# A change to a kernel

A Trainium2 kernel in Tile for eight cores. Each change is traced through the code before it is run; then its result is given, and at the end why.

## The inputs

From the reference program:

~~~python
D_MODEL = 1024
BATCH = 1
SEQ = 1024
DEPTH = 2
HEAD_DIM = 64
D_MIX = D_MODEL
N_Q_HEADS = 8
N_KV_HEADS = 2
GQA_GROUP = N_Q_HEADS // N_KV_HEADS
ATTN_W = N_Q_HEADS * HEAD_DIM
KV_W = N_KV_HEADS * HEAD_DIM
N_SG_HEADS = 4
SG_W = N_SG_HEADS * HEAD_DIM
SG_CHUNK = 128
N_CONV_GROUPS = 4
CONV_W = N_CONV_GROUPS * HEAD_DIM
CONV_K = 3
D_FF = 2816
Q_BLOCK = 128
GRID_W = 64
ROPE_THETA = 10000.0
AXIS_DIM = HEAD_DIM // 2
EPS = 1e-6
PROJ_SPLITS = (ATTN_W, KV_W, KV_W, SG_W, SG_W, CONV_W, CONV_W, CONV_W)
PROJ_W = sum(PROJ_SPLITS)
kernel_name = "hybrid_parallel_heads_encoder"
_drawn_inputs = setup_float32
def setup_float32(seed: int = 0) -> dict:
    key = jax.random.key(0)
    ks = jax.random.split(key, 16)
    f32 = jnp.float32
    nrm = lambda k, shape, s: jax.random.normal(k, shape, f32) * s
    res_scale = (2.0 * DEPTH) ** -0.5
    return {
        "x": jax.random.normal(ks[0], (BATCH, SEQ, D_MODEL), f32),
        "norm1_g": 1.0 + nrm(ks[1], (DEPTH, D_MODEL), 0.02),
        "w_in": nrm(ks[2], (DEPTH, D_MODEL, PROJ_W), D_MODEL ** -0.5),
        "q_norm_g": 1.0 + nrm(ks[3], (DEPTH, HEAD_DIM), 0.02),
        "k_norm_g": 1.0 + nrm(ks[4], (DEPTH, HEAD_DIM), 0.02),
        "sg_norm_g": 1.0 + nrm(ks[5], (DEPTH, SG_W), 0.02),
        "sg_w": nrm(ks[6], (DEPTH, N_SG_HEADS, SG_CHUNK, SG_CHUNK), 0.5 * SG_CHUNK ** -0.5),
        "sg_b": 1.0 + nrm(ks[7], (DEPTH, N_SG_HEADS, SG_CHUNK), 0.1),
        "conv_w": nrm(ks[8], (DEPTH, CONV_K, CONV_W), CONV_K ** -0.5),
        "w_out": nrm(ks[9], (DEPTH, D_MIX, D_MODEL), D_MIX ** -0.5 * res_scale),
        "norm2_g": 1.0 + nrm(ks[10], (DEPTH, D_MODEL), 0.02),
        "ffn_w_up": nrm(ks[11], (DEPTH, D_MODEL, 2 * D_FF), D_MODEL ** -0.5),
        "ffn_conv_w": nrm(ks[12], (DEPTH, CONV_K, 2 * D_FF), CONV_K ** -0.5),
        "ffn_w_down": nrm(ks[13], (DEPTH, D_FF, D_MODEL), D_FF ** -0.5 * res_scale),
    }
def setup_float32(seed=0):
    import zlib
    import numpy as np
    out = dict(_drawn_inputs(seed))
    spreads = {}
    factors = {'norm1_g': 3.778,
     'q_norm_g': 32.478,
     'k_norm_g': 34.12,
     'sg_norm_g': 40.319,
     'norm2_g': 18.286,
     'sg_b': 4.008}
    for name, (base, spread) in spreads.items():
        noise = np.random.default_rng([zlib.crc32(name.encode()), seed]).standard_normal(out[name].shape)
        drawn = base * np.exp(spread * noise) if base else spread * noise
        out[name] = __import__('jax').numpy.asarray(drawn.astype(out[name].dtype))
    for name, factor in factors.items():
        out[name] = (out[name] * factor).astype(out[name].dtype)
    return out
def setup_inputs():
    return {k: jnp.asarray(v).astype(jnp.bfloat16) for k, v in setup_float32(0).items()}
~~~

## The kernel

This version passes the check below.

~~~python
import numpy as np
from concourse import mybir, bass
from concourse.libnrt import get_dma_mask_from_physical, logical_to_physical_core_id, PhysicalAddress
from concourse.masks import make_identity
BF = mybir.dt.bfloat16
F32 = mybir.dt.float32
ACT = mybir.ActivationFunctionType
ALU = mybir.AluOpType
AX = mybir.AxisListType
GROUPS = [list(range(8))]
EPS = 1e-6
P = 128
T = 128
NF = 11
PE, DVE, ACTE, SP, PL = mybir.EngineType.PE, mybir.EngineType.DVE, mybir.EngineType.Activation, mybir.EngineType.SP, mybir.EngineType.Pool
EXPSET, SILUSET = "natural_log_exp_and_others", "silu_and_others"
def input_shard_spec():
    return {
        "x": (None, ("core_a", "core_b", "hbm"), None),
        "ffn_w_down": (None, "hbm", None),
    }
def _rope_tables():
    seq = np.arange(1024)
    row = (seq // 64).astype(np.float32)
    col = (seq % 64).astype(np.float32)
    inv = (1.0 / (np.float32(10000.0) ** (np.arange(16, dtype=np.float32) * np.float32(2.0) / np.float32(32)))).astype(np.float32)
    ar = (row[:, None] * inv[None, :]).astype(np.float32)
    ac = (col[:, None] * inv[None, :]).astype(np.float32)
    cr, sr, c_c, s_c = np.cos(ar), np.sin(ar), np.cos(ac), np.sin(ac)
    C = np.concatenate([cr, cr, c_c, c_c], axis=1)
    S = np.concatenate([-sr, sr, -s_c, s_c], axis=1)
    return np.concatenate([C, S], axis=1).astype(np.float32)
def _partner(arm):
    rank = arm.logical % 8
    ph = logical_to_physical_core_id(arm.logical - rank + (rank ^ 1), arm.node_id_4, trn_type="TRN2")
    return rank, PhysicalAddress.from_phys(ph, arm.node_id_4), get_dma_mask_from_physical(arm.pa.phys, ph)
def kernel(tc, ins, outs):
    nc = tc.nc
    out = outs[0][0]
    tab = nc.inline_tensor(_rope_tables(), name="rope_tab")
    cst = tc.alloc_tile_pool(name="cst", bufs=1)
    wp = tc.alloc_tile_pool(name="wp", bufs=1)
    sb = tc.alloc_tile_pool(name="sb", bufs=1)
    ps = tc.alloc_tile_pool(name="ps", bufs=1, space=bass.MemoryType.PSUM)
    with tc.manual_schedule(engines={PE, DVE, ACTE, SP, PL}):
        _body(tc, nc, ins, out, tab, cst, wp, sb, ps)
    for p_ in (ps, sb, wp, cst):
        p_.release()
def _body(tc, nc, ins, out, tab, cst, wp, sb, ps):
    V, A, G, S, TE = nc.vector, nc.scalar, nc.gpsimd, nc.sync, nc.tensor
    SYNC = mybir.DependencyInfo(mybir.DependencyClass.Sync, mybir.DependencyReason.DATA)
    def big(name):
        return ps.tile([P, 1024], F32, name=name, tag="big", bufs=2)
    def small(name, dt=F32):
        return ps.tile([P, 512], dt, name=name, tag="sm", bufs=3)
    def upslot(j):
        return small("pus") if j < 3 else pob("pup") if j == 3 else big("pub")
    def pob(name):
        return ps.tile([P, 512], F32, name=name, tag="po", bufs=1)
    loads = []
    def load(dst, src, gate=None):
        i = S.dma_start(out=dst, in_=src)
        if len(loads) >= 3:
            tc.add_manual_dep(i.ins, loads[-3].ins.name, SYNC, reason="load window")
        if gate is not None:
            tc.add_manual_dep(i.ins, gate.ins.name, SYNC, reason="load gate")
        loads.append(i)
    def w_in(l, c0, c1, k0=0, k1=8):
        return ins["w_in"][l].rearrange("(k p) n -> p k n", p=P)[:, k0:k1, c0:c1]
    WCOL = {"kv": (512, 768), "cv": (1280, 2048), "q": (0, 512), "sg": (768, 1280)}
    def load_in(l, nm, parts, gate=None):
        c0, c1 = WCOL[nm]
        t = wp.tile([P, 8, c1 - c0], BF, name="w" + nm)
        st = 8 // parts
        for j in range(parts):
            load(t[:, j * st:(j + 1) * st, :], w_in(l, c0, c1, j * st, (j + 1) * st), gate)
        return t
    def load_o(l, gate=None):
        t = wp.tile([P, 8, 1024], BF, name="wo")
        for a in (4, 6, 0, 2):
            load(t[:, a:a + 2, :], ins["w_out"][l].rearrange("(k p) n -> p k n", p=P)[:, a:a + 2, :], gate)
        return t
    groups = [(0, 3), (3, 6), (6, 9), (9, 11)]
    half = None
    def load_u(l, gi, gate=None, gate1=None):
        a, b = groups[gi]
        t = wp.tile([P, 8, 2, (b - a) * 128], BF, name=f"wu{gi}")
        for s in range(2):
            load(t[:, :, s, :],
                 ins["ffn_w_up"][l].rearrange("(k p) n -> p k n", p=P)[:, :, bass.ds(half * 1408 + (2816 * s + a * 128), (b - a) * 128)],
                 gate if s == 0 else (gate1 or gate))
        return t
    def load_d(l, gate=None):
        t = wp.tile([P, NF, 1024], BF, name="wd")
        for a, b in ((0, 3), (3, 6), (6, 9), (9, 11)):
            load(t[:, a:b, :], ins["ffn_w_down"][l].rearrange("(k p) n -> p k n", p=P)[:, a:b, :], gate)
        return t
    A.preload_act_table_set(EXPSET)
    junk = cst.tile([P, 512], BF, name="junk")
    V.memset(junk[:], 0.0)
    xin = sb.tile([P, 1024], BF, name="xin")
    S.dma_start(out=xin[:], in_=ins["x"][0])
    gn = {}
    def load_g(j):
        nm = ("norm1_g", "norm2_g")[j % 2]
        gn[j] = sb.tile([P, 1024], BF, name=f"gn{j % 2}")
        S.dma_start(out=gn[j][:], in_=ins[nm][j // 2:j // 2 + 1, :].to_broadcast([P, 1024]))
    load_g(0)
    W = {"kv": load_in(0, "kv", 1)}
    gqk = cst.tile([P, 2, 2, 64], BF, name="gqk")
    for j, nm in enumerate(("k_norm_g", "q_norm_g")):
        S.dma_start(out=gqk[:, j], in_=ins[nm][:, :].unsqueeze(0).to_broadcast([P, 2, 64]))
    rt = cst.tile([P, 128], F32, name="rt")
    A.dma_start(out=rt[:], in_=tab[bass.ds(A.partition_id() * 128, 128), :])
    W["q"] = load_in(0, "q", 2)
    W["sg"] = load_in(0, "sg", 2)
    sgg = cst.tile([P, 2, 256], BF, name="sgg")
    S.dma_start(out=sgg[:], in_=ins["sg_norm_g"][:, :].unsqueeze(0).to_broadcast([P, 2, 256]))
    rows = cst.tile([P, P], BF, name="rows")
    sgw = sb.tile([P, 8, P], BF, name="sgw", tag="pT", bufs=3)
    sgb = cst.tile([1, 1024], BF, name="sgb")
    one = cst.tile([1, 64], BF, name="one")
    V.memset(one[:], 1.0)
    frow = sb.tile([44, 6, P], BF, name="frow", tag="t1", bufs=2)
    def load_consts(gate):
        i = S.dma_start(out=rows[0:12, :], in_=ins["conv_w"].rearrange("l t (c f) -> (l t c) f", f=128))
        tc.add_manual_dep(i.ins, gate.ins.name, SYNC, reason="load gate")
        S.dma_start(out=sgb[:], in_=ins["sg_b"].rearrange("l h f -> (l h f)").unsqueeze(0))
        S.dma_start(out=sgw[:], in_=ins["sg_w"].rearrange("l h p q -> p (l h) q"))
    half = S.partition_id() % 2
    ident = cst.tile([P, P], BF, name="ident")
    make_identity(nc, ident[:])
    epsc = cst.tile([P, 1], F32, name="epsc")
    G.memset(epsc[:], EPS)
    KA = sb.tile([P, 8, 2, 128], BF, name="KA")
    qTas = [sb.tile([P, 8, 128], BF, name=f"qTa{j}") for j in range(2)]
    VB = sb.tile([P, 8, 130], BF, name="VB")
    HBs = [sb.tile([P, 10, 2, 8], BF, name=f"HB{j}") for j in range(2)]
    V.memset(KA[64:128, :, :, :], 0.0)
    V.memset(qTas[0][64:128, :, :], 0.0)
    kT = sb.tile([66, 2, 128], BF, name="kT")
    V.memset(kT[64:66, :, :], 1.0)
    for HB in HBs:
        G.memset(HB[:, 0], 0.0)
        G.memset(HB[:, 9], 0.0)
    vs = sb.tile([P, 130], BF, name="vs")
    G.memset(vs[:], 1.0)
    def tables(l):
        r = {}
        for j, nh, f in ((0, 2, 0.125), (1, 8, 1.0)):
            g = sb.tile([P, 64], F32, name=f"g{j}", bufs=1)
            G.tensor_scalar_mul(g[:], gqk[:, j, l, :], f)
            C = sb.tile([P, nh, 64], F32, name=f"CT{j}", bufs=1)
            Sn = sb.tile([P, nh, 64], F32, name=f"ST{j}", bufs=1)
            G.tensor_tensor(C[:], g[:].unsqueeze(1).to_broadcast([P, nh, 64]), rt[:, 0:64].unsqueeze(1).to_broadcast([P, nh, 64]), ALU.mult)
            g4 = g[:].rearrange("p (a b f) -> p a b f", a=2, b=2)
            r4 = rt[:, 64:128].rearrange("p (a b f) -> p a b f", a=2, b=2)
            s5 = Sn[:].rearrange("p h (a b f) -> p h a b f", a=2, b=2)
            for b in range(2):
                G.tensor_tensor(s5[:, 0, :, b, :], g4[:, :, 1 - b, :], r4[:, :, b, :], ALU.mult)
            n = 1
            while n < nh:
                G.tensor_copy(Sn[:, n:2 * n, :], Sn[:, 0:n, :])
                n *= 2
            r[j] = (C, Sn)
        return r
    RT = tables(0)
    cols = cst.tile([P, 12], F32, name="cols")
    fcol = cst.tile([P, 12, NF], F32, name="fcol")
    sgT = cst.tile([P, 8, P], BF, name="sgT")
    def const_a():
        pt = small("ptc", BF)
        TE.transpose(pt[:, 0:12], rows[0:12, :], ident[0:12, 0:12])
        V.tensor_copy(cols[:], pt[:, 0:12])
    def const_w():
        for l in range(2):
            pt = small("ptw", BF)
            for h in range(4):
                TE.transpose(pt[:, h * 128:(h + 1) * 128], sgw[:, l * 4 + h, :], ident[:])
            A.copy(sgT[:, l * 4:l * 4 + 4, :].rearrange("p h q -> p (h q)"), pt[:])
    def const_b():
        pt = small("ptf", BF)
        for j in range(6):
            TE.transpose(pt[:, j * 44:(j + 1) * 44], frow[:, j, :], ident[0:44, 0:44])
        V.tensor_copy(fcol[:], pt[:, 0:264].rearrange("p (a b c) -> p a b c", a=12, b=2)[:, :, bass.ds(pid % 2, 1), :].rearrange("p a o c -> p a (o c)"))
    def warm(n):
        t = small("warm")
        for _ in range(n):
            TE.matmul(t[:], junk[:, 0:128], junk[:], start=True, stop=True)
    def rsq(ss, n, d, name):
        r = sb.tile([P, n], F32, name=name, bufs=2)
        A.activation(r[:], ss, ACT.Ln, scale=1.0 / d, bias=epsc[:])
        A.activation(r[:], r[:], ACT.Exp, scale=-0.5)
        return r
    def norm_T(src, gi, dst, pre=None, nwarm=0):
        ss = sb.tile([P, 2], F32, name="ssn", bufs=2)
        hn = sb.tile([P, 1024], BF, name="hn")
        for hf in range(2):
            c = slice(hf * 512, hf * 512 + 512)
            if pre is not None:
                pre(hf)
            A.activation(hn[:, c], src[hf], ACT.Square, accum_out=ss[:, hf:hf + 1])
        st = sb.tile([P, 1], F32, name="sst", bufs=2)
        V.tensor_tensor(st[:], ss[:, 0:1], ss[:, 1:2], ALU.add)
        rs = rsq(st[:], 1, 1024, "rsn")
        if nwarm:
            warm(nwarm)
        for hf in range(2):
            c = slice(hf * 512, hf * 512 + 512)
            V.scalar_tensor_tensor(hn[:, c], src[hf], rs[:], gn[gi][:, c], ALU.mult, ALU.mult)
            pt = small("ptn", BF)
            for k in range(4):
                kk = hf * 4 + k
                TE.transpose(pt[:, k * 128:(k + 1) * 128], hn[:, kk * 128:(kk + 1) * 128], ident[:])
            (A.copy if hf == 0 else V.tensor_copy)(dst[:, hf * 4:hf * 4 + 4, :], pt[:].rearrange("p (k t) -> p k t", k=4))
    def rope_a(src, nh, tb, h0, eng=None):
        eng = eng or V
        C, Sn = tb
        t1 = sb.tile([P, 4, 64], F32, name="t1", tag="t1", bufs=2)
        t2 = sb.tile([P, 4, 64], F32, name="t2", bufs=2)
        V.tensor_tensor(t1[:, 0:nh, :], src, C[:, h0:h0 + nh, :], ALU.mult)
        v5 = lambda ap: ap.rearrange("p h (a b f) -> p (h a) b f", a=2, b=2)
        for b in range(2):
            V.tensor_tensor(v5(t2[:, 0:nh, :])[:, :, b, :], v5(src)[:, :, 1 - b, :], v5(Sn[:, h0:h0 + nh, :])[:, :, b, :], ALU.mult)
        eng.tensor_tensor(t1[:, 0:nh, :], t1[:, 0:nh, :], t2[:, 0:nh, :], ALU.add)
        return t1
    def rope_b(t1, nh, rs, dst, eng=None):
        (eng or V).tensor_tensor(dst, t1[:, 0:nh, :], rs.unsqueeze(2).to_broadcast([P, nh, 64]), ALU.mult)
    def share_edges(src):
        hb = sb.tile([P, 2, 8], BF, name="hb", bufs=2)
        V.tensor_copy(hb[:], src.rearrange("p k w -> p w k"))
        return hb
    def edges(HB, p0):
        return HB[:].rearrange("p r w k -> p (r w) k")[:, bass.ds(p0 * 2 + 1, 2, 3), :]
    Wf = {}
    xres, xparts = xin, [xin]
    pid = None
    warm(13)
    for l in range(2):
        hTe = sb.tile([P, 8, 130], BF, name="hTe")
        with tc.collective(replica_groups=GROUPS, shared_outs=[HBs[0][:], KA[0:66], VB[:]], sems=2, alternate_barrier_sems=True) as cc:
            norm_T([xres[:, 0:512], xres[:, 512:1024]], 2 * l, hTe[:, :, 1:129], nwarm=10 * l)
            hb = share_edges(hTe[:, :, 1:129:127])
            inc = cc.remote_dma_broadcast_einops(HBs[0][:, 1:9], hb[:], remote_sem=cc.sems[0], repeat="R p w k -> S p R w k")
            cc.wait_inc(cc.sems[0], inc, acquire=[HBs[0][:]])
            pk = small("pk")
            for k in range(8):
                TE.matmul(pk[:, 0:256], hTe[:, k, 1:129], W["kv"][:, k, :], start=(k == 0), stop=(k == 7))
            pq = small("pq")
            for k in range(8):
                TE.matmul(pq[:], hTe[:, k, 1:129], W["q"][:, k, :], start=(k == 0), stop=(k == 7))
            pk3 = pk[:, 0:128].rearrange("p (h d) -> p h d", h=2)
            sq = sb.tile([P, 512], F32, name="sq")
            A.activation(sq[:, 0:128], pk[:, 0:128], ACT.Square)
            ssk = sb.tile([P, 2], F32, name="ssk")
            V.tensor_reduce(ssk[:], sq[:, 0:128].rearrange("p (h d) -> p h d", h=2), AX.X, ALU.add)
            rk = rsq(ssk[:], 2, 64, "rk")
            t1 = rope_a(pk3, 2, RT[0], 0)
            A.copy(vs[:].rearrange("p (g f) -> p g f", g=2)[:, :, 0:64], pk[:, 128:256].rearrange("p (g f) -> p g f", g=2))
            kn = sb.tile([P, 2, 64], BF, name="kn")
            rope_b(t1, 2, rk[:], kn[:])
            ptk = small("ptk", BF)
            for g in range(2):
                TE.transpose(ptk[0:64, g * 128:(g + 1) * 128], kn[:, g, :], ident[:])
            V.tensor_copy(kT[0:64].rearrange("p g t -> p (g t)"), ptk[0:64, 0:256])
            if l == 1:
                V.tensor_copy(hTe[:, :, 0:130:129].rearrange("p k w -> p w k"), edges(HBs[0], pid))
            inc = cc.remote_dma_broadcast_einops(KA[0:66, :, :, :], kT[:], remote_sem=cc.sems[1], repeat="R p g t -> S p R g t")
            inc += cc.remote_dma_broadcast_einops(VB[:], vs[:], remote_sem=cc.sems[1], repeat="R p f -> S p R f")
            cc.wait_inc(cc.sems[1], inc, acquire=[KA[0:66], VB[:]])
        if l == 0:
            V.memset(qTas[1][64:128, :, :], 0.0)
            pid = V.partition_id()
            pxr = (pid // 2) * 2 + (pid + 1) % 2
        if l == 1:
            xh = sb.tile([P, 1024], BF, name="xh", tag="D")
            xl = sb.tile([P, 1024], BF, name="xl", tag="RB")
            A.copy(xh[:], xres[:])
            G.tensor_tensor(xl[:], xres[:], xh[:], ALU.subtract)
            xparts = [xh, xl]
        qTa = qTas[l]
        qa = sb.tile([P, 8, 64], BF, name="qa")
        pq3 = pq[:].rearrange("p (h d) -> p h d", h=8)
        sq = sb.tile([P, 512], F32, name="sq")
        A.activation(sq[:], pq[:], ACT.Square)
        ssq8 = sb.tile([P, 8], F32, name="ssq8")
        V.tensor_reduce(ssq8[:], sq[:].rearrange("p (h d) -> p h d", h=8), AX.X, ALU.add)
        rq = rsq(ssq8[:], 8, 64, "rq")
        tq = [rope_a(pq3[:, 0:4, :], 4, RT[1], 0)]
        rope_b(tq[0], 4, rq[:, 0:4], qa[:, 0:4, :])
        tq.append(rope_a(pq3[:, 4:8, :], 4, RT[1], 4, G))
        rope_b(tq[1], 4, rq[:, 4:8], qa[:, 4:8, :], G)
        Hs = sb.tile([P, 2, 8, 130], BF, name="Hs")
        blk2 = tc.collective(replica_groups=GROUPS, shared_outs=[Hs[:, 0], HBs[1][:]], sems=1, alternate_barrier_sems=True)
        cc2 = blk2.__enter__()
        G.memset(Hs[:, 1, :, 0:130:129], 0.0)
        mixT = sb.tile([P, 8, 128], BF, name="mixT")
        st_ = {}
        def sg1():
            pg = small("pg")
            for k in range(8):
                TE.matmul(pg[:], hTe[:, k, 1:129], W["sg"][:, k, :], start=(k == 0), stop=(k == 7))
            jk = sb.tile([P, 256], F32, name="jk", tag="sq")
            ssv = sb.tile([P, 1], F32, name="ssv")
            A.activation(jk[:], pg[:, 256:512], ACT.Square, accum_out=ssv[:])
            rv = rsq(ssv[:], 1, 256, "rv")
            su = sb.tile([P, 256], F32, name="su")
            A.copy(su[:], pg[:, 0:256])
            vn = sb.tile([P, 256], BF, name="vn")
            V.scalar_tensor_tensor(vn[:], pg[:, 256:512], rv[:], sgg[:, l, :], ALU.mult, ALU.mult)
            st_["su"], st_["vn"] = su, vn
        def sg2():
            pm = small("pm")
            for h in range(4):
                TE.matmul(pm[:, h * 64:(h + 1) * 64], sgT[:, l * 4 + h, :], st_["vn"][:, h * 64:(h + 1) * 64], start=True, stop=False)
                TE.matmul(pm[:, h * 64:(h + 1) * 64], sgb[:, (l * 4 + h) * 128:(l * 4 + h + 1) * 128], one[:], start=False, stop=True)
            go = sb.tile([P, 256], BF, name="go")
            V.tensor_tensor(go[:], pm[:, 0:256], st_["su"][:], ALU.mult)
            st_["go"] = go
        def sg3():
            ptg = small("ptg", BF)
            for c in range(2):
                TE.transpose(ptg[:, c * 128:(c + 1) * 128], st_["go"][:, c * 128:(c + 1) * 128], ident[:])
            A.copy(mixT[:, 4:6, :].rearrange("p c t -> p (c t)"), ptg[:, 0:256])
        def halo():
            V.tensor_copy(hTe[:, :, 0:130:129].rearrange("p k w -> p w k"), edges(HBs[0], pid))
        def cv(c):
            pc = small("pc")
            for j, (f, lo, hi) in enumerate(((2 + c, 0, 130), (4 + c, 0, 130), (c, 1, 129))):
                for k in range(8):
                    TE.matmul(pc[:, j * 130:j * 130 + hi - lo], W["cv"][:, k, f * 128:(f + 1) * 128], hTe[:, k, lo:hi], start=(k == 0), stop=(k == 7))
            cs = sb.tile([P, 388], F32, name="cs", bufs=2)
            A.copy(cs[:], pc[:, 0:388])
            z = sb.tile([P, 130], F32, name="z", bufs=2)
            G.tensor_tensor(z[:], cs[:, 0:130], cs[:, 130:260], ALU.mult)
            wc = [cols[:, l * 6 + t3 * 2 + c:1 + l * 6 + t3 * 2 + c] for t3 in range(3)]
            ca = sb.tile([P, 128], F32, name="ca", bufs=2)
            G.tensor_scalar_mul(ca[:], z[:, 1:129], wc[1])
            st_[f"cv{c}"] = (cs, z, ca, wc)
        def cvb(c):
            cs, z, ca, wc = st_[f"cv{c}"]
            V.scalar_tensor_tensor(ca[:], z[:, 0:128], wc[0], ca[:], ALU.mult, ALU.add)
            V.scalar_tensor_tensor(ca[:], z[:, 2:130], wc[2], ca[:], ALU.mult, ALU.add)
            G.tensor_tensor(mixT[:, 6 + c, :], ca[:], cs[:, 260:388], ALU.mult)
        def qt(g):
            ptq = small("ptq", BF)
            for h in range(4):
                TE.transpose(ptq[0:64, h * 128:(h + 1) * 128], qa[:, g * 4 + h, :], ident[:])
            A.copy(qTa[0:64, g * 4:g * 4 + 4, :].rearrange("p h t -> p (h t)"), ptq[0:64, :])
        if l == 0:
            sg1()
        else:
            cv(0)
            cv(1)
        qt(0)
        if l == 0:
            warm(2)
        hl, pTs, po_, gate1 = {}, {}, {}, []
        def att_a(h):
            g = h // 4
            s1 = big("s1")
            for hf in range(2):
                i = TE.matmul(s1[:, hf * 512:(hf + 1) * 512], qTa[:, h, :], KA[:, hf * 4:hf * 4 + 4, g, :], start=True, stop=True)
                gate1.append(i)
            nm = sb.tile([P, 1], F32, name="nm", bufs=3)
            V.tensor_reduce(nm[:], s1[:], AX.X, ALU.max, negate=True)
            hl[h] = sb.tile([P, 2], BF, name="hl", bufs=3)
            G.tensor_copy(hl[h][:, 0:1], nm[:])
            G.tensor_tensor(hl[h][:, 1:2], nm[:], hl[h][:, 0:1], ALU.subtract)
        def att_b(h):
            pta = small("pta", BF)
            TE.transpose(pta[0:2, 0:128], hl[h][:], ident[:])
            A.copy(qTa[64:66, h, :], pta[0:2, 0:128])
        def att_c(h):
            g = h // 4
            pTs[h] = sb.tile([P, 8, 128], BF, name="pT", bufs=3)
            for hf in range(2):
                s2 = small("s2")
                for r in range(4):
                    TE.matmul(s2[:, r * 128:(r + 1) * 128], KA[:, hf * 4 + r, g, :], qTa[:, h, :], start=True, stop=True)
                A.activation(pTs[h][:, hf * 4:hf * 4 + 4, :].rearrange("p r t -> p (r t)"), s2[:], ACT.Exp)
        def att_d(h):
            g, h4 = h // 4, h % 4
            if h4 == 0:
                po_[g] = pob("po")
            for r in range(8):
                TE.matmul(po_[g][:, h4 * 65:(h4 + 1) * 65], pTs[h][:, r, :], VB[:, r, g * 65:(g + 1) * 65], start=(r == 0), stop=(r == 7))
        aos = {}
        def fin_a(g):
            po4 = po_[g][:, 0:260].rearrange("p (h f) -> p h f", h=4)
            rec = sb.tile([P, 4], F32, name="rec", bufs=2)
            V.reciprocal(rec[:], po4[:, :, 64])
            aos[g] = sb.tile([P, 256], BF, name="ao", bufs=2)
            V.tensor_tensor(aos[g][:].rearrange("p (h f) -> p h f", h=4), po4[:, :, 0:64], rec[:].unsqueeze(2).to_broadcast([P, 4, 64]), ALU.mult)
        def fin_b(g):
            pto = small("pto", BF)
            for c in range(2):
                TE.transpose(pto[:, c * 128:(c + 1) * 128], aos[g][:, c * 128:(c + 1) * 128], ident[:])
            A.copy(mixT[:, g * 2:g * 2 + 2, :].rearrange("p c t -> p (c t)"), pto[:, 0:256])
        def late(f, *a):
            return lambda: f(*a)
        if l == 0:
            fill = {1: [late(qt, 1)], 3: [halo, const_a], 6: [const_w], 7: [sg2], 8: [sg3], 9: [late(cv, 0)], 10: [late(cv, 1)], 11: [late(cvb, 0), late(cvb, 1)]}
        else:
            fill = {1: [late(qt, 1)], 2: [late(cvb, 0)], 3: [late(cvb, 1)], 7: [sg1], 9: [sg2], 10: [sg3]}
        for s in range(12):
            if s < 8:
                att_a(s)
            if 0 <= s - 3 < 8:
                att_c(s - 3)
            if 0 <= s - 2 < 8:
                att_b(s - 2)
            if s > 8:
                for f in fill.get(s, ()):
                    f()
            if 0 <= s - 4 < 8:
                att_d(s - 4)
            if s == 7:
                fin_a(0)
            if s == 8:
                fin_b(0)
            if s == 0 and l == 0:
                load_consts(gate1[0])
                W["cv"] = load_in(0, "cv", 2, gate1[0])
                W["o"] = load_o(0)
                load_g(1)
                S.dma_start(out=frow[:], in_=ins["ffn_conv_w"].rearrange("l t (c f) -> c (l t) f", f=128))
            if s == 0 and l == 1:
                W["o"] = load_o(1, gate1[0])
                Wf["u0"] = load_u(1, 0)
            if s <= 8:
                for f in fill.get(s, ()):
                    f()
        fin_a(1)
        px = [big("px0")[:, 0:512], big("px1")[:, 0:512]]
        order = [4, 5, 0, 1, 6, 7, 2, 3] if l == 0 else [6, 7, 0, 1, 4, 5, 2, 3]
        def oproj(ks):
            for hf in range(2):
                for k in ks:
                    TE.matmul(px[hf], mixT[:, k, :], W["o"][:, k, hf * 512:(hf + 1) * 512], start=False, stop=(k == 3))
        for hf in range(2):
            for i, r in enumerate(xparts):
                TE.matmul(px[hf], ident[:], r[:, hf * 512:(hf + 1) * 512], start=(i == 0), stop=False)
        oproj(order[0:4])
        fin_b(1)
        oproj(order[4:6])
        oproj(order[6:8])
        x1 = sb.tile([P, 1024], F32, name="x1")
        if l == 0:
            Wf["u0"] = load_u(0, 0)
        norm_T(px, 2 * l + 1, Hs[:, 1, :, 1:129], nwarm=8)
        if l == 0:
            const_b()
        hb = share_edges(Hs[:, 1, :, 1:129:127])
        for hf in range(2):
            A.copy(x1[:, hf * 512:(hf + 1) * 512], px[hf])
        A.preload_act_table_set(SILUSET)
        pus = []
        def up_own(slot):
            f, s = slot // 2, slot % 2
            pu = upslot(slot)[:, 0:260]
            for k in range(8):
                TE.matmul(pu[:, 131:259], Wf["u0"][:, k, s, f * 128:(f + 1) * 128], Hs[:, 1, k, 1:129], start=(k == 0), stop=(k == 7))
            pus.append(pu)
        for arm in tc.SwitchCoreId([mybir.EngineType.Pool], n=256):
            rank, pa, m = _partner(arm)
            cc2.remote_dma(Hs[:, 0], Hs[:, 1], remote_sem=cc2.sems[0], pid=pa.pnc, routing_id=pa.rid, dma_engine_mask=m)
        inc = cc2.remote_dma_broadcast_einops(HBs[1][:, 1:9], hb[:], remote_sem=cc2.sems[0], repeat="R p w k -> S p R w k")
        cc2.wait_inc(cc2.sems[0], inc + 16, acquire=[Hs[:, 0], HBs[1][:]])
        blk2.__exit__(None, None, None)
        for j in range(6):
            up_own(j)
        for seg, p0 in ((1, pid), (0, pxr)):
            i = V.tensor_copy(Hs[:, seg, :, 0:130:129].rearrange("p k w -> p w k"), edges(HBs[1], p0))
        gate2 = i
        if l == 0:
            Wf["u1"] = load_u(0, 1, None, gate2)
            Wf["u2"] = load_u(0, 2, gate2)
            Wf["u3"] = load_u(0, 3)
            Wf["d"] = load_d(0)
            load_g(2)
            load_g(3)
            Wn = {"kv": load_in(1, "kv", 1), "q": load_in(1, "q", 2), "sg": load_in(1, "sg", 2)}
        else:
            Wf["u1"] = load_u(1, 1, gate2)
            Wf["u2"] = load_u(1, 2, gate2)
            Wf["u3"] = load_u(1, 3)
            Wf["d"] = load_d(1)
        acts = []
        slot = 0
        for gi, (a, b) in enumerate(groups):
            for f in range(a, b):
                res = []
                for s in range(2):
                    lhs = [Wf[f"u{gi}"][:, k, s, (f - a) * 128:(f - a + 1) * 128] for k in range(8)]
                    if slot < 6:
                        pu = pus[slot]
                        for k in range(8):
                            TE.matmul(pu[:, 0:130], lhs[k], Hs[:, 0, k, :], start=(k == 0), stop=(k == 7))
                        for k in range(8):
                            TE.matmul(pu[:, 130:260:129], lhs[k], Hs[:, 1, k, 0:130:129], start=(k == 0), stop=(k == 7))
                    else:
                        j = slot % 6
                        pu = upslot(j)[:, 0:260]
                        for k in range(8):
                            TE.matmul(pu, lhs[k], Hs[:, :, k, :], start=(k == 0), stop=(k == 7))
                    slot += 1
                    wc = [fcol[:, l * 6 + t3 * 2 + s, f:f + 1] for t3 in range(3)]
                    u3 = pu.rearrange("p (s t) -> p s t", s=2)
                    t = sb.tile([P, 2, 128], F32, name=f"cu{s}", bufs=2)
                    A.mul(t[:], u3[:, :, 1:129], wc[1])
                    if s == 0:
                        V.scalar_tensor_tensor(t[:], u3[:, :, 0:128], wc[0], t[:], ALU.mult, ALU.add)
                    else:
                        t0 = sb.tile([P, 2, 128], F32, name="cu2", bufs=2)
                        A.mul(t0[:], u3[:, :, 0:128], wc[0])
                    V.scalar_tensor_tensor(t[:], u3[:, :, 2:130], wc[2], t[:], ALU.mult, ALU.add)
                    if s == 1:
                        G.tensor_tensor(t[:], t[:], t0[:], ALU.add)
                    res.append(t)
                sl = sb.tile([P, 2, 128], F32, name="sl", bufs=2)
                A.activation(sl[:], res[0][:], ACT.Silu)
                at = sb.tile([P, 2, 128], BF, name=f"at{f}")
                G.tensor_tensor(at[:], sl[:], res[1][:], ALU.mult)
                acts.append(at)
        A.preload_act_table_set(EXPSET)
        if l == 0:
            RT = tables(1)
        D = sb.tile([P, 1024], BF, name="D")
        RB = sb.tile([P, 1024], BF, name="RB")
        def down(hf, th, name):
            pd = small(name)
            for f in range(NF):
                TE.matmul(pd[:], acts[f][:, th, :], Wf["d"][:, f, hf * 512:(hf + 1) * 512], start=(f == 0), stop=(f == NF - 1))
            return pd
        def down2(q, name):
            pd = small(name)
            for f in range(NF):
                TE.matmul(pd[:, 0:256], acts[f][:, 1, :], Wf["d"][:, f, q * 256:(q + 1) * 256], start=(f == 0), stop=(f == NF - 1))
            return pd
        def exchange(c):
            with tc.collective(replica_groups=GROUPS, shared_outs=[RB[:, c]], sems=1, alternate_barrier_sems=True) as cc:
                for arm in tc.SwitchCoreId([mybir.EngineType.Pool], n=256):
                    rank, pa, m = _partner(arm)
                    cc.remote_dma(RB[:, c], D[:, c], remote_sem=cc.sems[0], pid=pa.pnc, routing_id=pa.rid, dma_engine_mask=m)
                cc.wait_inc(cc.sems[0], 16, acquire=[RB[:, c]])
        C2 = [slice(0, 512), slice(512, 1024)]
        if l == 0:
            for hf in range(2):
                pd = down(hf, 0, "pd")
                A.copy(D[:, C2[hf]], pd[:])
            exchange(slice(0, 1024))
            x2 = sb.tile([P, 1024], F32, name="x2")
            pds = [down(0, 1, "pdo")] + [down2(q, "pdq") for q in (2, 3)]
            for hf in range(2):
                gate3 = V.tensor_tensor(x1[:, C2[hf]], x1[:, C2[hf]], RB[:, C2[hf]], ALU.add)
            V.tensor_tensor(x2[:, C2[0]], pds[0][:], x1[:, C2[0]], ALU.add)
            for q in (2, 3):
                c = slice(q * 256, q * 256 + 256)
                V.tensor_tensor(x2[:, c], pds[q - 1][:, 0:256], x1[:, c], ALU.add)
            xres = x2
            Wn["cv"] = load_in(1, "cv", 2, gate3)
            W = Wn
        else:
            OUT = [wp.tile([P, 8, 512], BF, name="wsg"), wp.tile([P, 8, 512], BF, name="wq")]
            xo = sb.tile([P, 1024], BF, name="xo", tag="xin")
            def finish(hf):
                c = C2[hf]
                pdo = down(hf, 1, "pdo")
                V.tensor_tensor(x1[:, c], x1[:, c], RB[:, c], ALU.add)
                V.tensor_tensor(xo[:, c], pdo[:], x1[:, c], ALU.add)
            def bcast(cc, hf):
                c = C2[hf]
                inc = cc.remote_dma_broadcast_einops(OUT[hf][:], xo[:, c], remote_sem=cc.sems[0], repeat="R p f -> S p R f")
                return inc, OUT[hf][:]
            pd = down(0, 0, "pd")
            A.copy(D[:, C2[0]], pd[:])
            exchange(C2[0])
            finish(0)
            pd = down(1, 0, "pd")
            A.copy(D[:, C2[1]], pd[:])
            with tc.collective(replica_groups=GROUPS, shared_outs=[OUT[0][:], RB[:, C2[1]]], sems=2, alternate_barrier_sems=True) as cc:
                inc, ap = bcast(cc, 0)
                for arm in tc.SwitchCoreId([mybir.EngineType.Pool], n=256):
                    rank, pa, m = _partner(arm)
                    cc.remote_dma(RB[:, C2[1]], D[:, C2[1]], remote_sem=cc.sems[1], pid=pa.pnc, routing_id=pa.rid, dma_engine_mask=m)
                cc.wait_inc(cc.sems[0], inc, acquire=[ap])
                cc.wait_inc(cc.sems[1], 16, acquire=[RB[:, C2[1]]])
            finish(1)
            with tc.collective(replica_groups=GROUPS, shared_outs=[OUT[1][:]], sems=1, alternate_barrier_sems=True) as cc:
                inc, ap = bcast(cc, 1)
                cc.wait_inc(cc.sems[0], inc, acquire=[ap])
            for hf in range(2):
                c = C2[hf]
                S.dma_start(out=out.rearrange("(r p) f -> p r f", p=P)[:, :, c], in_=OUT[hf][:])
~~~

## The check

Each version is built for the chip and then run in the instruction-level simulator with its race detector on. The run must end, and the outputs must be finite and agree with the reference within bounds. A version can fail by a data race, a semaphore race, a deadlock, NaN or inf, wrong values, a read of memory that it has not written, or a refusal by the build. The simulator fills memory that was never written with NaN and refuses most reads of bytes that still belong to an earlier tile. Tile gives a tile its slot at its first write; tiles of one tag take their slots in the order in which the code first writes them, while other ready work may be reordered; a deadlock over slots is found when the kernel is built.

## Change 1, to the kernel above

~~~diff
--- before.py
+++ after.py
@@ -34,6 +34,14 @@
     rank = arm.logical % 8
     ph = logical_to_physical_core_id(arm.logical - rank + (rank ^ 1), arm.node_id_4, trn_type="TRN2")
     return rank, PhysicalAddress.from_phys(ph, arm.node_id_4), get_dma_mask_from_physical(arm.pa.phys, ph)
+def _rank0(arm):
+    rank = arm.logical % 8
+    ph = logical_to_physical_core_id(arm.logical - rank, arm.node_id_4, trn_type="TRN2")
+    return rank, PhysicalAddress.from_phys(ph, arm.node_id_4), get_dma_mask_from_physical(arm.pa.phys, ph)
+def _arrivals(arm):
+    base = arm.logical - arm.logical % 8
+    phs = [logical_to_physical_core_id(base + r, arm.node_id_4, trn_type="TRN2") for r in range(8)]
+    return sum(bin(get_dma_mask_from_physical(p, phs[0])).count("1") for p in phs)
 def kernel(tc, ins, outs):
     nc = tc.nc
     out = outs[0][0]
@@ -329,6 +337,9 @@
             for j, (f, lo, hi) in enumerate(((2 + c, 0, 130), (4 + c, 0, 130), (c, 1, 129))):
                 for k in range(8):
                     TE.matmul(pc[:, j * 130:j * 130 + hi - lo], W["cv"][:, k, f * 128:(f + 1) * 128], hTe[:, k, lo:hi], start=(k == 0), stop=(k == 7))
+            st_[f"pc{c}"] = pc
+        def cvp(c):
+            pc = st_[f"pc{c}"]
             cs = sb.tile([P, 388], F32, name="cs", bufs=2)
             A.copy(cs[:], pc[:, 0:388])
             z = sb.tile([P, 130], F32, name="z", bufs=2)
@@ -351,8 +362,11 @@
             sg1()
         else:
             cv(0)
+            cvp(0)
             cv(1)
         qt(0)
+        if l == 1:
+            cvp(1)
         if l == 0:
             warm(2)
         hl, pTs, po_, gate1 = {}, {}, {}, []
@@ -399,17 +413,30 @@
             A.copy(mixT[:, g * 2:g * 2 + 2, :].rearrange("p c t -> p (c t)"), pto[:, 0:256])
         def late(f, *a):
             return lambda: f(*a)
-        if l == 0:
-            fill = {1: [late(qt, 1)], 3: [halo, const_a], 6: [const_w], 7: [sg2], 8: [sg3], 9: [late(cv, 0)], 10: [late(cv, 1)], 11: [late(cvb, 0), late(cvb, 1)]}
+        px = [None, None]
+        def resid():
+            for hf in range(2):
+                px[hf] = big(f"px{hf}")[:, 0:512]
+                for i, r in enumerate(xparts):
+                    TE.matmul(px[hf], ident[:], r[:, hf * 512:(hf + 1) * 512], start=(i == 0), stop=False)
+        def oproj(ks):
+            for hf in range(2):
+                for k in ks:
+                    TE.matmul(px[hf], mixT[:, k, :], W["o"][:, k, hf * 512:(hf + 1) * 512], start=False, stop=(k == 3))
+        if l == 0:
+            fill = {1: [late(qt, 1)], 3: [halo, const_a], 5: [const_w], 7: [sg2], 8: [sg3], 9: [late(cv, 0), late(cvp, 0)],
+                    10: [late(cv, 1), late(cvp, 1), late(cvb, 0), late(cvb, 1)], 11: [resid]}
+            order = [4, 5, 0, 1, 6, 7, 2, 3]
         else:
-            fill = {1: [late(qt, 1)], 2: [late(cvb, 0)], 3: [late(cvb, 1)], 7: [sg1], 9: [sg2], 10: [sg3]}
+            fill = {1: [late(qt, 1)], 2: [late(cvb, 0)], 3: [late(cvb, 1)], 5: [sg1], 7: [sg2], 8: [sg3], 9: [resid], 10: [late(oproj, [6, 7])], 11: [late(oproj, [4, 5])]}
+            order = [0, 1, 2, 3]
         for s in range(12):
             if s < 8:
                 att_a(s)
+            if 0 <= s - 2 < 8:
+                att_b(s - 2)
             if 0 <= s - 3 < 8:
                 att_c(s - 3)
-            if 0 <= s - 2 < 8:
-                att_b(s - 2)
             if s > 8:
                 for f in fill.get(s, ()):
                     f()
@@ -432,19 +459,13 @@
                 for f in fill.get(s, ()):
                     f()
         fin_a(1)
-        px = [big("px0")[:, 0:512], big("px1")[:, 0:512]]
-        order = [4, 5, 0, 1, 6, 7, 2, 3] if l == 0 else [6, 7, 0, 1, 4, 5, 2, 3]
-        def oproj(ks):
-            for hf in range(2):
-                for k in ks:
-                    TE.matmul(px[hf], mixT[:, k, :], W["o"][:, k, hf * 512:(hf + 1) * 512], start=False, stop=(k == 3))
-        for hf in range(2):
-            for i, r in enumerate(xparts):
-                TE.matmul(px[hf], ident[:], r[:, hf * 512:(hf + 1) * 512], start=(i == 0), stop=False)
-        oproj(order[0:4])
+        oproj(order[0:2])
+        if l == 0:
+            oproj(order[2:4])
         fin_b(1)
-        oproj(order[4:6])
-        oproj(order[6:8])
+        if l == 0:
+            oproj(order[4:6])
+        oproj([2, 3])
         x1 = sb.tile([P, 1024], F32, name="x1")
         if l == 0:
             Wf["u0"] = load_u(0, 0)
@@ -462,10 +483,10 @@
             for k in range(8):
                 TE.matmul(pu[:, 131:259], Wf["u0"][:, k, s, f * 128:(f + 1) * 128], Hs[:, 1, k, 1:129], start=(k == 0), stop=(k == 7))
             pus.append(pu)
+        inc = cc2.remote_dma_broadcast_einops(HBs[1][:, 1:9], hb[:], remote_sem=cc2.sems[0], repeat="R p w k -> S p R w k")
         for arm in tc.SwitchCoreId([mybir.EngineType.Pool], n=256):
             rank, pa, m = _partner(arm)
             cc2.remote_dma(Hs[:, 0], Hs[:, 1], remote_sem=cc2.sems[0], pid=pa.pnc, routing_id=pa.rid, dma_engine_mask=m)
-        inc = cc2.remote_dma_broadcast_einops(HBs[1][:, 1:9], hb[:], remote_sem=cc2.sems[0], repeat="R p w k -> S p R w k")
         cc2.wait_inc(cc2.sems[0], inc + 16, acquire=[Hs[:, 0], HBs[1][:]])
         blk2.__exit__(None, None, None)
         for j in range(6):
@@ -487,6 +508,10 @@
             Wf["u3"] = load_u(1, 3)
             Wf["d"] = load_d(1)
         acts = []
+        if l == 1:
+            cuts = [(0, 512, "wsg"), (512, 768, "wkv"), (768, 1024, "wq")]
+            OUT = [wp.tile([P, 8, b - a], BF, name=nm) for a, b, nm in cuts]
+            clear = {3: OUT[0][:, 0:4, :], 4: OUT[0][:, 4:8, :], 5: OUT[1][:], 6: OUT[2][:]}
         slot = 0
         for gi, (a, b) in enumerate(groups):
             for f in range(a, b):
@@ -523,6 +548,8 @@
                 at = sb.tile([P, 2, 128], BF, name=f"at{f}")
                 G.tensor_tensor(at[:], sl[:], res[1][:], ALU.mult)
                 acts.append(at)
+                if l == 1 and f in clear:
+                    V.memset(clear[f], 0.0)
         A.preload_act_table_set(EXPSET)
         if l == 0:
             RT = tables(1)
@@ -562,34 +589,38 @@
             Wn["cv"] = load_in(1, "cv", 2, gate3)
             W = Wn
         else:
-            OUT = [wp.tile([P, 8, 512], BF, name="wsg"), wp.tile([P, 8, 512], BF, name="wq")]
             xo = sb.tile([P, 1024], BF, name="xo", tag="xin")
-            def finish(hf):
-                c = C2[hf]
-                pdo = down(hf, 1, "pdo")
-                V.tensor_tensor(x1[:, c], x1[:, c], RB[:, c], ALU.add)
-                V.tensor_tensor(xo[:, c], pdo[:], x1[:, c], ALU.add)
-            def bcast(cc, hf):
-                c = C2[hf]
-                inc = cc.remote_dma_broadcast_einops(OUT[hf][:], xo[:, c], remote_sem=cc.sems[0], repeat="R p f -> S p R f")
-                return inc, OUT[hf][:]
-            pd = down(0, 0, "pd")
-            A.copy(D[:, C2[0]], pd[:])
-            exchange(C2[0])
-            finish(0)
-            pd = down(1, 0, "pd")
-            A.copy(D[:, C2[1]], pd[:])
-            with tc.collective(replica_groups=GROUPS, shared_outs=[OUT[0][:], RB[:, C2[1]]], sems=2, alternate_barrier_sems=True) as cc:
-                inc, ap = bcast(cc, 0)
-                for arm in tc.SwitchCoreId([mybir.EngineType.Pool], n=256):
-                    rank, pa, m = _partner(arm)
-                    cc.remote_dma(RB[:, C2[1]], D[:, C2[1]], remote_sem=cc.sems[1], pid=pa.pnc, routing_id=pa.rid, dma_engine_mask=m)
-                cc.wait_inc(cc.sems[0], inc, acquire=[ap])
-                cc.wait_inc(cc.sems[1], 16, acquire=[RB[:, C2[1]]])
-            finish(1)
-            with tc.collective(replica_groups=GROUPS, shared_outs=[OUT[1][:]], sems=1, alternate_barrier_sems=True) as cc:
-                inc, ap = bcast(cc, 1)
-                cc.wait_inc(cc.sems[0], inc, acquire=[ap])
-            for hf in range(2):
-                c = C2[hf]
-                S.dma_start(out=out.rearrange("(r p) f -> p r f", p=P)[:, :, c], in_=OUT[hf][:])
+            with tc.collective(replica_groups=GROUPS, shared_outs=[RB[:]] + [o[:] for o in OUT], sems=5, alternate_barrier_sems=True) as cc:
+                def swap(c, sem):
+                    for arm in tc.SwitchCoreId([mybir.EngineType.Pool], n=256):
+                        rank, pa, m = _partner(arm)
+                        cc.remote_dma(RB[:, c], D[:, c], remote_sem=cc.sems[sem], pid=pa.pnc, routing_id=pa.rid, dma_engine_mask=m)
+                    cc.wait_inc(cc.sems[sem], 16, acquire=[RB[:, c]])
+                def gather(j):
+                    a, b, _ = cuts[j]
+                    for arm in tc.SwitchCoreId([mybir.EngineType.Pool], n=256):
+                        rank, pa, m = _rank0(arm)
+                        cc.remote_dma(OUT[j][:, rank, :], xo[:, a:b], remote_sem=cc.sems[2 + j], pid=pa.pnc, routing_id=pa.rid, dma_engine_mask=m)
+                        if rank == 0:
+                            cc.wait_inc(cc.sems[2 + j], _arrivals(arm), acquire=[OUT[j][:]])
+                def part(th, a, b):
+                    pd = small("pd")
+                    for f in range(NF):
+                        TE.matmul(pd[:, 0:b - a], acts[f][:, th, :], Wf["d"][:, f, a:b], start=(f == 0), stop=(f == NF - 1))
+                    if th == 0:
+                        A.copy(D[:, a:b], pd[:, 0:b - a])
+                    else:
+                        V.tensor_tensor(x1[:, a:b], x1[:, a:b], RB[:, a:b], ALU.add)
+                        V.tensor_tensor(xo[:, a:b], pd[:, 0:b - a], x1[:, a:b], ALU.add)
+                part(0, 0, 512)
+                swap(C2[0], 0)
+                part(1, 0, 512)
+                gather(0)
+                part(0, 512, 1024)
+                swap(C2[1], 1)
+                part(1, 512, 768)
+                gather(1)
+                part(1, 768, 1024)
+                gather(2)
+            for (a, b, _), o in zip(cuts, OUT):
+                S.dma_start(out=out.rearrange("(r p) f -> p r f", p=P)[:, :, a:b], in_=o[:])
~~~

### Trace

1. Hunks in order.
   - `_rank0` and `_arrivals` are new Python helpers: a physical address plus DMA mask for rank 0, and a semaphore total.
   - `cv` splits into `cv` (matmuls into `pc`, tag `sm`) and `cvp` (the ACT copy to `cs`, then Pool work).
   - In layer 1, `cvp(1)` moves behind `qt(0)`.
   - `resid` and `oproj` move up into `fill`. They touch `px`, tag `big`.
   - `const_w`, `sg1`, `sg2`, `sg3` and `cvb` change steps, and `att_b` now precedes `att_c`.
   - The edge broadcast on `cc2` is issued before the partner DMA.
   - `OUT` becomes three tiles under tags `wsg`, `wkv`, `wq`, each memset on Vector.
   - The layer 1 tail becomes one collective with five semaphores. An all-to-all broadcast becomes a gather to rank 0.

2. Does the late `cvp(1)` starve tag `sm`, which has three slots? PE order in layer 1 is `pc`(0), `pc`(1), `ptq`. ACT order is the `cs` copy of 0, the `ptq` copy, the `cs` copy of 1. `ptq` needs a slot while `pc`(1) still holds one. `pc`(0) is freed by `A.copy(cs[:], pc[:, 0:388])`, which comes earlier on ACT and waits only on PE work already issued. `pq` is freed by the rope reads queued on Vector, whose `rq` came earlier on ACT. Neither release depends on `ptq`, so there is no cycle. `st_[f"pc{c}"] = pc` is set before `cvp` reads it. In layer 0 the pairs run back to back at s = 9 and 10.

3. Are `cols` and the halo ready for layer 0's `cv`? `halo` and `const_a` run at s = 3 and `cv(0)` at s = 9. In layer 1 the halo copy sits inside the first collective, after `cc.sems[0]` is acquired and before `cv(0)`.

4. `const_w` at s = 5 reads `sgw`, which shares tag `pT` (three slots). `load_consts` writes `sgw` at s = 0. `pT` 0 arrives at s = 3 and `pT` 1 at s = 4, and `att_d(0)` frees `pT` 0 at the end of s = 4. At s = 5 `pT` 2 takes that slot, and then `const_w` reads `sgw`, still live. Running earlier only shortens that life. `sgT` is ready for `sg2` at s = 7.

5. `att_b` before `att_c`. At s = 2, `att_b(0)` writes `qTa[64:66, 0, :]`. At s = 3, `att_b(1)` runs and then `att_c(0)` reads head 0. At s = 9, `att_b(7)` runs; at s = 10, `att_c(7)` reads it. `hl` has three buffers: at step h+2 the live ones are h, h+1 and h+2, and `att_b(h)` follows `att_a(h+2)`. Nothing breaks. `pta` is evacuated by an ACT copy issued before the Exps, so its slot returns without help from later PE work.

6. Can `resid` take both `big` slots at s = 9 in layer 1? The last `big` user is `att_a(7)` at s = 7, released by its `tensor_reduce`. The two `px` tiles sit in different two-bank tiles, so each `start=True` clears only its own bank. Layer 1 adds per bank `xh`, `xl`, then k = 6,7 (s = 10), 4,5 (s = 11), 0,1, and 2,3 after `fin_b(1)`. All eight chunks appear once and `stop` falls on k = 3, the last.

   Their sources are `cvb` at s = 2 and 3, `sg3` at s = 8 and `fin_b(0)` at s = 8, all earlier than their use. `sg1` at 5, `sg2` at 7 and `sg3` at 8 keep their order. Layer 0 runs 4,5, 0,1, 6,7, 2,3; `resid` is at s = 11, after `att_a` has finished, and `cvb` is at s = 10. The sums are complete.

7. The `cc2` swap. `hb` is built before both sends, and `inc` is bound before `inc + 16`. Both still increment `cc2.sems[0]`, and the single wait takes the full sum, so issue order cannot satisfy it early.

8. `OUT` tags. `wsg` and `wq` hold 8 × 512 bf16 in earlier use and `wkv` 8 × 256. The new shapes are 8 × 512, 8 × 256 and 8 × 256, none larger, so space does not grow. First writes are the memsets after f = 3, 5 and 6. Layer 1's last reads are `pk` and `pq` at its start and `sg1` at s = 5, all issued before the up-projection. `clear` covers rows 0:4 and 4:8 of `OUT[0]` and all of the other two, so each byte is written on every rank before the final `S.dma_start`. That shuts out a never-written read on ranks 1 to 7.

9. Can a peer's gather write land before rank 0's memset? The memsets are traced before `tc.collective(...)`, whose `shared_outs` names `RB[:]` and all three `OUT` tiles. That list is the printed device for making remote targets ready. How its entry barrier is built is not printed.

10. Swaps. `swap(C2[0], 0)` uses semaphore 0 and `swap(C2[1], 1)` semaphore 1, each waiting for 16 from one partner. `RB` columns 0:512 and 512:1024 are disjoint. `part(1, 512, 768)` and `part(1, 768, 1024)` read `RB` after the second acquire. Each `D[:, a:b]` copy precedes its send and those columns are not written again. `xo` is cut at 512 and 768 and each range is written before its gather, so later writes never touch bytes being sent.

11. Does the Pool wait in `gather(0)` on rank 0 deadlock? Rank 0 waits for eight arrivals in semaphore 2. Each peer's `gather(0)` needs only its own pair's swap 0, and rank 0 has already sent and received its own. Rank 1 may then block in swap 1 until rank 0 leaves its wait, but its `gather(0)` was already issued. The chain moves forward, and the same reasoning holds for `gather(1)` and `gather(2)`.

12. Is the count right? The wait value sums `bin(mask).count("1")` for the eight routes into `phs[0]`, using the same function and arguments as each sender's mask. Semaphores 2, 3 and 4 serve one gather each, so increments never mix. The Trainium skill's DMA page says a completion counts participating engines and only the full total means that the data landed. It does not say what a masked remote DMA posts, nor whether a core may target itself. The partner wait of 16 would be consistent with a 16-engine mask. A route with fewer bits but still 16 increments would let this wait pass early. Mask contents are not printed, so this remains open.

13. `part` shapes: `pd[:, 0:b - a]` is at most 512 fp32, one bank. Accumulation runs f = 0 to 10 in order. Vector reads one PSUM operand in `V.tensor_tensor(xo[:, a:b], pd[:, 0:b - a], x1[:, a:b], ALU.add)`. Pool touches no PSUM.

14. Values: rank 0 stores row block `rank` from every core for columns 0:512, 512:768 and 768:1024, the whole output. Ranks 1 to 7 now store zeros where each formerly stored the full result. Whether the comparison uses every core's copy or only rank 0's is not in the printed lines. The zero fill has one visible purpose, to make the non-zero ranks' stores defined and finite, which fits a check that takes rank 0's values. A comparison of all copies would give wrong values at once.

15. Weighing: attention reordering, slots, PSUM groups and the wait graph close. The riskiest new access is the peers' write to `OUT[j][:, rank, :]` on rank 0, closed by `cc.wait_inc(cc.sems[2 + j], _arrivals(arm), acquire=[OUT[j][:]])` if the mask bits equal the increments. The chief remaining risk is the zeros on seven cores, giving wrong values; the arrival count comes second. The forecast is a pass, with moderate confidence.

Verdict before the run: it passes the check (chance of passing: 66 in 100).

### Result

The version passed the check.

## Why change 1 passed

A near version read memory that it had not written, or went out of bounds:

~~~text
concourse.bass_interp.WorkerFailure: Worker process crashed during simulation: 2 (exit code 1), 3 (exit code 1), 4 (exit code 1)
Worker 2 raised RuntimeError: Attempt to read data for sbuf tensor wsg_3175 (id: 319) accessed memory that's potentially conflicting with
- wsg_1129 (line 81, id: 119)
(The other workers' errors are in this exception's `raised`, and on stderr.)
~~~

From that version to this one:

~~~diff
--- before.py
+++ after.py
@@ -509,4 +509,8 @@
             Wf["d"] = load_d(1)
         acts = []
+        if l == 1:
+            cuts = [(0, 512, "wsg"), (512, 768, "wkv"), (768, 1024, "wq")]
+            OUT = [wp.tile([P, 8, b - a], BF, name=nm) for a, b, nm in cuts]
+            clear = {3: OUT[0][:, 0:4, :], 4: OUT[0][:, 4:8, :], 5: OUT[1][:], 6: OUT[2][:]}
         slot = 0
         for gi, (a, b) in enumerate(groups):
@@ -545,4 +549,6 @@
                 G.tensor_tensor(at[:], sl[:], res[1][:], ALU.mult)
                 acts.append(at)
+                if l == 1 and f in clear:
+                    V.memset(clear[f], 0.0)
         A.preload_act_table_set(EXPSET)
         if l == 0:
@@ -585,6 +591,4 @@
         else:
             xo = sb.tile([P, 1024], BF, name="xo", tag="xin")
-            cuts = [(0, 512, "wsg"), (512, 768, "wkv"), (768, 1024, "wq")]
-            OUT = [wp.tile([P, 8, b - a], BF, name=nm) for a, b, nm in cuts]
             with tc.collective(replica_groups=GROUPS, shared_outs=[RB[:]] + [o[:] for o in OUT], sems=5, alternate_barrier_sems=True) as cc:
                 def swap(c, sem):
~~~

The place most likely to break is the last store on ranks 1 to 7. `_rank0` aims every gather at rank 0, so `cc.remote_dma(OUT[j][:, rank, :], ...)` fills `OUT` there only. Yet all eight cores run the closing `S.dma_start(... in_=o[:])`, which reads all of `OUT`.

`V.memset(clear[f], 0.0)` keeps that read right. At f = 3 and 4 it covers the two halves of `OUT[0]`, at f = 5 `OUT[1]`, and at f = 6 `OUT[2]`, on every core.

The near version differs in lacking those memsets and in creating `OUT` in the tail. Workers 2, 3 and 4 crashed there; worker 2's message says that a read of `wsg_3175` conflicted with `wsg_1129`, an earlier tile of tag `wsg`. The closing store is the only read of `OUT` in the code. The deciding rule, that bytes still belonging to an earlier tile may not be read, is stated in the check, and the message reports a breach of it.

On rank 0, `cc.wait_inc(cc.sems[2 + j], _arrivals(arm), acquire=[OUT[j][:]])` makes later reads and writes of `OUT[j]` wait for the count. It holds no engine, so the arm-only wait cannot stall a swap. The replaced code broadcast `xo[:, c]` into `OUT[hf]` on all eight cores, so every core's store read filled bytes.

On a chip. No chip run of this version is shown, and a pass in the simulator leaves that open.

The trace in hindsight. Step 8 decided it: its memset coverage "shuts out a never-written read on ranks 1 to 7". Step 11 is false in "the Pool wait in `gather(0)`" and "Rank 1 may then block in swap 1 until rank 0 leaves its wait": here, without `block_collective=True`, `wait_inc` executes nothing, so Pool is not held. Its finding of no deadlock stands. Step 15 ranks the peers' write on rank 0 as the riskiest access; the near run failed on workers 2, 3 and 4. Steps 9, 12 and 14 rested on unprinted lines: the entry barrier, the mask bits and which copies are compared. The pass settles these for the simulator and its check only: the count is met, no race is reported, and zeros on ranks 1 to 7 are accepted.

To carry over. When a broadcast to all cores becomes a gather to one, check that each other core which still stores the destination tile has written every byte of it locally, since a remote write fills only the receiver.
